# Pre-norm and modulation path reworked: sample columns handled in one batch through y, prompt feed split into six groups, first-layer slot-1 work delayed

A Trainium2 kernel in raw Bass, reviewed for correctness before it was run.

## The reference

~~~python
import jax, jax.numpy as jnp
from jax import lax
import numpy as np
D_MODEL = 1024
BATCH = 1
SEQ = 256
DEPTH = 2
DEC_BATCH = 8
DEC_SEQ = 8
PAST_LEN = 2048
PAGE_SIZE = 128
D_MIX = D_MODEL
D_ATTN = D_MIX // 2
D_HG = D_MIX // 4
D_CONV = D_MIX - D_ATTN - D_HG
HEAD_DIM = 64
N_HEADS = D_ATTN // HEAD_DIM
N_KV_HEADS = 2
D_KV = N_KV_HEADS * HEAD_DIM
WINDOW = 128
ROPE_THETA = 10000.0
HG_DV = 64
HG_HEADS = D_HG // HG_DV
HG_DK = 64
D_FORGET = HG_HEADS * HG_DK
HG_CHUNK = 64
CONV_WIDTH = 3
D_IN = D_ATTN + 2 * D_KV + 2 * D_FORGET + 2 * D_HG + 3 * D_CONV
D_FF = 2816
FFN_RES_WEIGHT = 0.5
N_SUB = 3
RMS_EPS = 1e-6
NEG_BIG = -1e30
kernel_name = 'hymba_hgrn2_swa_conv_macaron_step'
F32 = jnp.float32
def rms_norm(x, g):
    xf = x.astype(F32)
    y = xf * lax.rsqrt(jnp.mean(xf * xf, axis=-1, keepdims=True) + RMS_EPS)
    return (y * g.astype(F32)).astype(x.dtype)
def rope(x, pos):
    half = x.shape[-1] // 2
    inv = jnp.power(ROPE_THETA, -jnp.arange(half, dtype=F32) / half)
    ang = pos.astype(F32)[:, None] * inv[None, :]
    cos = jnp.cos(ang)[None, :, None, :]
    sin = jnp.sin(ang)[None, :, None, :]
    xf = x.astype(F32)
    x1, x2 = xf[..., :half], xf[..., half:]
    return jnp.concatenate([x1 * cos - x2 * sin, x2 * cos + x1 * sin], axis=-1).astype(x.dtype)
def swiglu(h, w_in, w_out):
    g, u = jnp.split(h @ w_in, 2, axis=-1)
    return (jax.nn.silu(g) * u) @ w_out
def sink_attend(q, k, v, q_pos, k_pos, sinks):
    scale = HEAD_DIM ** -0.5
    s = jnp.einsum('bnqhgd,bnkhd->bnhgqk', q, k).astype(F32) * scale
    diff = q_pos[:, :, None] - k_pos[:, None, :]
    mask = (diff >= 0) & (diff < WINDOW) & (k_pos[:, None, :] >= 0)
    s = jnp.where(mask[None, :, None, None], s, NEG_BIG)
    sink = sinks.astype(F32).reshape(N_KV_HEADS, N_HEADS // N_KV_HEADS)[None, None, :, :, None, None]
    m = jnp.maximum(jnp.max(s, axis=-1, keepdims=True), sink)
    p = jnp.exp(s - m)
    p = p / (jnp.sum(p, axis=-1, keepdims=True) + jnp.exp(sink - m))
    return jnp.einsum('bnhgqk,bnkhd->bnqhgd', p.astype(v.dtype), v)
def window_attention(q, k, v, pos0, sinks, kv_prev):
    B, T = q.shape[0], q.shape[1]
    G = N_HEADS // N_KV_HEADS
    if kv_prev is None:
        nb = T // WINDOW
        qb = q.reshape(B, nb, WINDOW, N_KV_HEADS, G, HEAD_DIM)
        kb = k.reshape(B, nb, WINDOW, N_KV_HEADS, HEAD_DIM)
        vb = v.reshape(B, nb, WINDOW, N_KV_HEADS, HEAD_DIM)
        kk = jnp.concatenate([jnp.concatenate([jnp.zeros_like(kb[:, :1]), kb[:, :-1]], axis=1), kb], axis=2)
        vv = jnp.concatenate([jnp.concatenate([jnp.zeros_like(vb[:, :1]), vb[:, :-1]], axis=1), vb], axis=2)
        q_pos = pos0 + jnp.arange(T).reshape(nb, WINDOW)
        k_pos = pos0 + (jnp.arange(nb) * WINDOW)[:, None] + jnp.arange(-WINDOW, WINDOW)[None, :]
        o = sink_attend(qb, kk, vv, q_pos, k_pos, sinks)
        keep = min(WINDOW, T)
        new_k, new_v = k[:, T - keep:], v[:, T - keep:]
    else:
        k_prev, v_prev = kv_prev
        P = k_prev.shape[1]
        k_all = jnp.concatenate([k_prev.astype(k.dtype), k], axis=1)
        v_all = jnp.concatenate([v_prev.astype(v.dtype), v], axis=1)
        q_pos = (pos0 + jnp.arange(T))[None, :]
        k_pos = (pos0 - P + jnp.arange(P + T))[None, :]
        o = sink_attend(q.reshape(B, 1, T, N_KV_HEADS, G, HEAD_DIM), k_all[:, None], v_all[:, None],
                        q_pos, k_pos, sinks)
        new_k, new_v = k_all[:, T:], v_all[:, T:]
    return o.reshape(B, T, D_ATTN), new_k, new_v
def hgrn2_chunked(q, logf, v, S0):
    B, T = q.shape[0], q.shape[1]
    L = min(HG_CHUNK, T)
    nC = -(-T // L)
    pad = nC * L - T
    padw = ((0, 0), (0, pad), (0, 0), (0, 0))
    q = jnp.pad(q, padw)
    logf = jnp.pad(logf, padw)
    v = jnp.pad(v, padw)
    k = -jnp.expm1(logf)
    def to_chunks(a):
        return a.reshape(B, nC, L, HG_HEADS, a.shape[-1]).transpose(1, 0, 3, 2, 4)
    causal = jnp.tril(jnp.ones((L, L), dtype=bool))[None, None, :, :, None]
    def step(S, inp):
        qc, lfc, kc, vc = inp
        b = jnp.cumsum(lfc, axis=2)
        diff = b[:, :, :, None, :] - b[:, :, None, :, :]
        dec = jnp.exp(jnp.where(causal, diff, NEG_BIG))
        A = jnp.einsum('bhtk,bhsk,bhtsk->bhts', qc, kc, dec)
        o = jnp.einsum('bhts,bhsv->bhtv', A, vc) + jnp.einsum('bhtk,bhkv->bhtv', qc * jnp.exp(b), S)
        bL = b[:, :, -1:, :]
        S = jnp.exp(bL[:, :, 0, :])[..., None] * S + jnp.einsum('bhsk,bhsv->bhkv', kc * jnp.exp(bL - b), vc)
        return S, o
    S, o = lax.scan(step, S0, (to_chunks(q), to_chunks(logf), to_chunks(k), to_chunks(v)))
    o = o.transpose(1, 0, 3, 2, 4).reshape(B, nC * L, HG_HEADS, HG_DV)[:, :T]
    return o, S
def short_conv(u, prev, w):
    T = u.shape[1]
    full = jnp.concatenate([prev.astype(u.dtype), u], axis=1)
    y = full[:, 0:T] * w[0]
    for j in range(1, CONV_WIDTH):
        y = y + full[:, j:j + T] * w[j]
    return y, full[:, T:]
def mixer(h, pos0, kv_prev, S0, conv_prev, lb, w_in, w_out, sinks, gnorm, cw):
    B, T = h.shape[0], h.shape[1]
    sizes = [D_ATTN, D_KV, D_KV, D_FORGET, D_FORGET, D_HG, D_HG, D_CONV, D_CONV, D_CONV]
    z = h @ w_in
    qa, ka, va, qh, fh, ih, gh, bc, cc, hc = jnp.split(z, np.cumsum(sizes)[:-1].tolist(), axis=-1)
    pos = pos0 + jnp.arange(T)
    q = rope(qa.reshape(B, T, N_HEADS, HEAD_DIM), pos)
    k = rope(ka.reshape(B, T, N_KV_HEADS, HEAD_DIM), pos)
    v = va.reshape(B, T, N_KV_HEADS, HEAD_DIM)
    o_attn, new_k, new_v = window_attention(q, k, v, pos0, sinks, kv_prev)
    lbf = lb.reshape(HG_HEADS, HG_DK).astype(F32)
    f = lbf + (1.0 - lbf) * jax.nn.sigmoid(fh.reshape(B, T, HG_HEADS, HG_DK).astype(F32))
    logf = jnp.log(f)
    o_hg, S_new = hgrn2_chunked(qh.reshape(B, T, HG_HEADS, HG_DK).astype(F32), logf,
                                ih.reshape(B, T, HG_HEADS, HG_DV).astype(F32), S0.astype(F32))
    o_hg = rms_norm(o_hg, gnorm).reshape(B, T, D_HG).astype(h.dtype) * jax.nn.silu(gh)
    y_conv, conv_new = short_conv(cc * hc, conv_prev, cw)
    y_conv = bc * y_conv
    out = jnp.concatenate([o_attn, o_hg, y_conv], axis=-1) @ w_out
    return out, new_k, new_v, S_new, conv_new
def layer(x, c, pos0, kv_prev, S0, conv_prev, lb, p):
    a_w, a_b, g_pre, g_post, f_in, f_out, m_in, m_out, sinks, gnorm, cw = p
    B = x.shape[0]
    mod = (jax.nn.silu(c) @ a_w + a_b).reshape(B, N_SUB, 3, D_MODEL)[:, :, :, None, :]
    def modulate(y, i):
        return rms_norm(y, g_pre[i]) * (1.0 + mod[:, i, 1]) + mod[:, i, 0]
    def residual(y, out, i, w):
        return y + w * mod[:, i, 2] * rms_norm(out, g_post[i])
    x = residual(x, swiglu(modulate(x, 0), f_in[0], f_out[0]), 0, FFN_RES_WEIGHT)
    mix, new_k, new_v, S_new, conv_new = mixer(modulate(x, 1), pos0, kv_prev, S0, conv_prev, lb,
                                                m_in, m_out, sinks, gnorm, cw)
    x = residual(x, mix, 1, 1.0)
    x = residual(x, swiglu(modulate(x, 2), f_in[1], f_out[1]), 2, FFN_RES_WEIGHT)
    return x, new_k, new_v, S_new, conv_new
def setup_inputs(seed: int = 0) -> dict:
    key = jax.random.key(seed)
    ks = jax.random.split(key, 24)
    def nrm(k, shape, s):
        return jax.random.normal(k, shape, F32) * s
    win_buf = min(WINDOW, PAST_LEN)
    return {
        'x_prompt': nrm(ks[0], (BATCH, SEQ, D_MODEL), 1.0),
        'x_sample': nrm(ks[1], (DEC_BATCH, DEC_SEQ, D_MODEL), 1.0),
        'cache_k_win': nrm(ks[2], (DEPTH, DEC_BATCH, win_buf, N_KV_HEADS, HEAD_DIM), 1.0),
        'cache_v_win': nrm(ks[3], (DEPTH, DEC_BATCH, win_buf, N_KV_HEADS, HEAD_DIM), 1.0),
        'state_hgrn': nrm(ks[4], (DEPTH, DEC_BATCH, HG_HEADS, HG_DK, HG_DV), 0.5),
        'state_conv': nrm(ks[5], (DEPTH, DEC_BATCH, CONV_WIDTH - 1, D_CONV), 1.0),
        'c_prompt': nrm(ks[6], (BATCH, D_MODEL), 1.0),
        'c_sample': nrm(ks[7], (DEC_BATCH, D_MODEL), 1.0),
        'ada_w': nrm(ks[8], (DEPTH, D_MODEL, N_SUB * 3 * D_MODEL), 0.5 * D_MODEL ** -0.5),
        'ada_b': nrm(ks[9], (DEPTH, N_SUB * 3 * D_MODEL), 0.01),
        'norm_pre': 1.0 + nrm(ks[10], (DEPTH, N_SUB, D_MODEL), 0.05),
        'norm_post': 1.0 + nrm(ks[11], (DEPTH, N_SUB, D_MODEL), 0.05),
        'ffn_w_in': nrm(ks[12], (DEPTH, 2, D_MODEL, 2 * D_FF), D_MODEL ** -0.5),
        'ffn_w_out': nrm(ks[13], (DEPTH, 2, D_FF, D_MODEL), D_FF ** -0.5),
        'mix_w_in': nrm(ks[14], (DEPTH, D_MODEL, D_IN), D_MODEL ** -0.5),
        'mix_w_out': nrm(ks[15], (DEPTH, D_MIX, D_MODEL), D_MIX ** -0.5),
        'attn_sinks': nrm(ks[16], (DEPTH, N_HEADS), 0.5),
        'hgrn_lower_bounds': nrm(ks[17], (DEPTH, D_FORGET), 0.5),
        'hgrn_gnorm': 1.0 + nrm(ks[18], (DEPTH, HG_DV), 0.05),
        'conv_w': nrm(ks[19], (DEPTH, CONV_WIDTH, D_CONV), CONV_WIDTH ** -0.5),
    }
def reference(x_prompt, x_sample, cache_k_win, cache_v_win, state_hgrn, state_conv, c_prompt, c_sample,
              ada_w, ada_b, norm_pre, norm_post, ffn_w_in, ffn_w_out, mix_w_in, mix_w_out,
              attn_sinks, hgrn_lower_bounds, hgrn_gnorm, conv_w):
    sm = jax.nn.softmax(hgrn_lower_bounds.astype(F32), axis=0)
    lbs = jnp.cumsum(sm, axis=0) - sm[0:1]
    yp, ys = x_prompt, x_sample
    kp_l, vp_l, sp_l, cp_l = [], [], [], []
    ks_l, vs_l, ss_l, cs_l = [], [], [], []
    for l in range(DEPTH):
        p = (ada_w[l], ada_b[l], norm_pre[l], norm_post[l], ffn_w_in[l], ffn_w_out[l],
             mix_w_in[l], mix_w_out[l], attn_sinks[l], hgrn_gnorm[l], conv_w[l])
        S0p = jnp.zeros((yp.shape[0], HG_HEADS, HG_DK, HG_DV), F32)
        cv0p = jnp.zeros((yp.shape[0], CONV_WIDTH - 1, D_CONV), yp.dtype)
        yp, k1, v1, s1, c1 = layer(yp, c_prompt, 0, None, S0p, cv0p, lbs[l], p)
        ys, k2, v2, s2, c2 = layer(ys, c_sample, PAST_LEN, (cache_k_win[l], cache_v_win[l]),
                                   state_hgrn[l], state_conv[l], lbs[l], p)
        kp_l.append(k1); vp_l.append(v1); sp_l.append(s1.astype(state_hgrn.dtype)); cp_l.append(c1)
        ks_l.append(k2); vs_l.append(v2); ss_l.append(s2.astype(state_hgrn.dtype)); cs_l.append(c2)
    new_k_win_prompt = jnp.stack(kp_l)
    new_v_win_prompt = jnp.stack(vp_l)
    new_state_hgrn_prompt = jnp.stack(sp_l)
    new_state_conv_prompt = jnp.stack(cp_l)
    new_k_win_sample = jnp.stack(ks_l)
    new_v_win_sample = jnp.stack(vs_l)
    new_state_hgrn_sample = jnp.stack(ss_l)
    new_state_conv_sample = jnp.stack(cs_l)
    return (yp, ys, new_k_win_prompt, new_v_win_prompt, new_state_hgrn_prompt, new_state_conv_prompt,
            new_k_win_sample, new_v_win_sample, new_state_hgrn_sample, new_state_conv_sample)
_drawn_inputs = setup_inputs
def setup_inputs(seed=0):
    import zlib
    import numpy as np
    out = dict(_drawn_inputs(seed))
    spreads = {}
    factors = {}
    for name, (base, spread) in spreads.items():
        noise = np.random.default_rng([zlib.crc32(name.encode()), seed]).standard_normal(out[name].shape)
        drawn = base * np.exp(spread * noise) if base else spread * noise
        out[name] = __import__('jax').numpy.asarray(drawn.astype(out[name].dtype))
    for name, factor in factors.items():
        out[name] = (out[name] * factor).astype(out[name].dtype)
    return out
~~~

## The kernel before

This version passed the check below.

Parts that the change does not touch are left out, as marked.

~~~python
from contextlib import ExitStack
import numpy as np
import concourse.bass as bass
from concourse import mybir
F32 = mybir.dt.float32
F32R = mybir.dt.float32r
ACT = mybir.ActivationFunctionType
ALU = mybir.AluOpType
AX = mybir.AxisListType
P = 128
D = 1024
KT = D // P
DEPTH = 2
TP, NB, TS = 256, 8, 8
T = TP + NB * TS
NS = 1 + NB
DFF = 2816
FT = DFF // P
NH, NKV, HD, WIN = 8, 2, 64, 128
NG = NH // NKV
PAST = 2048
THETA = 10000.0
EPS = 1e-6
NEG = -1e30
SCALE = HD ** -0.5
FMIN = 2.0 ** -63
IT_IN, IT_OUT, IT_MI, IT_MO = 11, 4, 5, 2
W_IN, W_OUT = KT * 256, (FT // 2) * 256
OFF_F0I = 0
OFF_F0O = OFF_F0I + IT_IN
OFF_MI = OFF_F0O + IT_OUT
OFF_MO = OFF_MI + IT_MI
OFF_F1I = OFF_MO + IT_MO
OFF_F1O = OFF_F1I + IT_IN
ITS = OFF_F1O + IT_OUT
PIECES = 8
CHUNKS = 9
FIRST = [[2, 3], [4, 5], [6, 7], [8, 9], [10], [11], [12], [13], [14], [15]]
FIRST_HOMES = ["ada", "C0", "ada", "C1", "ada", "C2", "ada", "C0", "ada", "C1"] + ["ada"] * 6
FFN_GAP = ["S0", "S1", "ada", "B0", "B1", "B2", "C0", "C1"]
OUT_GAP = ["P0", "P1", "P2", "P3", "ada", "S0", "S1", "P0"]
IN_TAIL = ["ada", "M", "N", "ada"]
HOMES = FIRST_HOMES + FFN_GAP + IN_TAIL + OUT_GAP + FFN_GAP + ["ada"] * 4 + FFN_GAP + IN_TAIL + OUT_GAP[:4]
AT_GAP, AT_TAIL, AT_OUT, AT_FFN = {0: 16, 2: 36, 3: 48}, (24, 56), (28, 60), {3: 44}
FRONT, BEHIND = 4, {0: 4, 1: 4, 2: 4, 3: 4, 4: 0}
WHOLE = {2: 4, 4: 7}
AHEAD = 5
LANDS = 16
HHL0, Z0, BIG0 = 5120, 5120, 14656
STAGE = {"S0": (0, 1024), "S1": (2048, 3072), "M": (0, 2560), "N": (1024, 3584),
# ... lines 51 to 54 left out
Z_F, Z_Q, Z_I, Z_K, Z_V, Z_A, Z_CC, Z_CH, Z_G, Z_B = 0, 2, 4, 6, 7, 8, 12, 14, 16, 18
NZ = 20
DIAG = -1
LEVELS = [0, 1, 2, DIAG, 3, 4, 5]
NL = len(LEVELS)
NLS = 4
CH = 64
USED = [l * ITS + o for l in range(DEPTH) for o in (OFF_F0O + IT_OUT - 1, OFF_MO + IT_MO - 1, OFF_F1O + IT_OUT - 1)]
C_ID, C_ROT, C_ONE, C_BD, C_SEL = 0, 128, 256, 384, 512
C_COS = 528
C_SIN = C_COS + T
C_MP = C_SIN + T
C_MS = C_MP + 256
C_GR = C_MS + 2 * 192
C_SQ = C_GR + NL * CH
C_RS = C_SQ + NB
NC_ = C_RS + T
R_AB, R_PRE, R_POST, R_SINK, R_SINKS, R_GN, R_CW = 0, 72, 96, 120, 128, 130, 131
NR = 137
ACT_CHAIN = 7
POOL_CHAIN = 10
SUMS = ((0, 2), (2, 4), (4, 6), (6, 7), (7, 8))
FEEDS = ((0, 1), (1, 2), (2, 4), (4, 6), (6, 8))
SEG = TP + 2 + NB * (TS + 2)
def constants():
    c = np.zeros((P, NC_), np.float32)
    i = np.arange(P)
    c[i, C_ID + i] = 1
    lo = i % HD < HD // 2
    c[(i + 32)[lo], C_ROT + i[lo]] = -1
    c[(i - 32)[~lo], C_ROT + i[~lo]] = 1
    c[:, C_ONE:C_ONE + P] = 1
    c[:, C_BD:C_BD + P] = (i[:, None] // 64 == i[None, :] // 64)
    for j in range(4):
        for s in range(NS):
            c[32 * j + s, C_SEL + s] = 1
    half = HD // 2
    inv = np.power(np.float32(THETA), -np.arange(half, dtype=np.float32) / np.float32(half)).astype(np.float32)
    pos = np.concatenate([np.arange(TP), np.tile(PAST + np.arange(TS), NB)]).astype(np.float32)
    ang = (pos[None, :] * inv[i % half][:, None]).astype(np.float32)
    c[:, C_COS:C_COS + T] = np.cos(ang)
# ... lines 96 to 112 left out
    r = np.ones(T, np.float32)
    r[0:TP:CH] = 0
    r[TP::TS] = 0
    c[:, C_RS:C_RS + T] = r
    return c
def trunk(nc, A, O):
    ctx = ExitStack()
    with ctx:
        def sb(name, shape, dt=F32):
            return ctx.enter_context(nc.sbuf_tensor(name, shape, dt))
        def sem(name):
            return ctx.enter_context(nc.semaphore(name))
        x = sb("x", [P, KT, T])
        y = sb("y", [P, KT, T])
        sq = sb("sq", [P, KT, T])
        raw = sb("raw", [P, 2, W_OUT])
        with ExitStack() as split_scope:
            WHI = split_scope.enter_context(nc.sbuf_tensor("WHI", [P, 2, W_OUT], F32R))
            WLO = split_scope.enter_context(nc.sbuf_tensor("WLO", [P, 2, W_OUT], F32R))
# ... lines 132 to 142 left out
        adp = sb("adp", [P, 512])
        mod = [sb(f"mod{g}", [P, 24, NS]) for g in "ABC"]
        rt = sb("rt", [P, T])
        rst = sb("rst", [P, T])
        rst2 = sb("rst2", [P, T])
        acc = sb("acc", [P, T])
# ... lines 149 to 151 left out
        with ExitStack() as ffn_scope:
            hmh = ffn_scope.enter_context(nc.sbuf_tensor("hmh", [P, KT, T], F32R))
            hml = ffn_scope.enter_context(nc.sbuf_tensor("hml", [P, KT, T], F32R))
            hhl = ffn_scope.enter_context(nc.sbuf_tensor("hhl", [P, FT, 2, T], F32R))
        with ExitStack() as stage_scope:
            stage = stage_scope.enter_context(nc.sbuf_tensor("stage", [P, 19200], F32))
# ... lines 158 to 163 left out
        PS = ctx.enter_context(nc.psum_tensor("PS", [P, 8, 512], F32))
# ... lines 165 to 167 left out
        yf = y[:, :, :].rearrange("p a b -> p (a b)")
        sf = sq[:, :, :].rearrange("p a b -> p (a b)")
        kk, bb, eb = yf[:, 0:640], yf[:, 640:1280], yf[:, 1280:1920]
        tail = raw[:, :, W_IN:W_OUT]
# ... lines 172 to 178 left out
        LV = big[:, 0:3840].rearrange("p (l a t) -> p l (a t)", l=6, a=2)
        DS = tail[:, :, 0:512].rearrange("p s (c a v) -> p s c a v", c=2, a=2)
# ... lines 181 to 184 left out
        SS = [w[:, :, 514:707] for w in wt]
        va = big[:, 3860:4244].rearrange("p (a b) -> p a b", a=3)
        up = big[:, 4244:4920].rearrange("p (a t) -> p a t", a=2)
        PT = yf[:, 0:2048].rearrange("p (s t) -> p s t", s=4)
        qs = tail[:, 1, 512:768].rearrange("p (b r) -> p b r", b=NB)
        PT0 = sf[:, 0:1024].rearrange("p (s t) -> p s t", s=2)
        PC = yf[:, 2048:2560]
        PN = sf[0:64, 1536:2048]
# ... lines 193 to 205 left out
        def chunk_of(n, j):
            return 3 * n + j
        def fed(n):
            return KT + len(FEEDS) * (n - 1)
        def home(p):
            if HOMES[p] == "ada":
# ... lines 212 to 233 left out
        s_hh = sem("s_hh")
        s_hl = sem("s_hl")
        s_sqp = sem("s_sqp")
        s_sqd = sem("s_sqd")
        s_acc = sem("s_acc")
        s_pst = sem("s_pst")
        s_pr = sem("s_pr")
        s_x = sem("s_x")
        s_sqx = sem("s_sqx")
        s_xst = sem("s_xst")
        s_r = sem("s_r")
        s_mt = sem("s_mt")
        s_half = sem("s_half")
        s_last = sem("s_last")
        s_ys = sem("s_ys")
        s_hmh = sem("s_hmh")
        s_hml = sem("s_hml")
        s_ms = sem("s_ms")
        s_za = sem("s_za")
        s_zd = sem("s_zd")
        s_cache = sem("s_cache")
        s_out = sem("s_out")
        s_st = sem("s_st")
        s_rt0 = sem("s_rt0")
        s_ach = sem("s_ach")
        s_dch = sem("s_dch")
        s_pch = sem("s_pch")
        s_held = sem("s_held")
        s_pch2 = sem("s_pch2")
        ev = {}
        for n in ("e f g b d0 e0 z0 ends eb kh0 kh itp it ktp kt gr am ds dss obk oev osq ost orr og oh "
                  "lv us un vm dsm s0n rot qk vtp vt sc scd ex exn pt ptd pv pvd ss ssd sex sexn spt sptd spv spvd "
                  "cv cst mixl kvo exd at lbd lbe gs sc0 ob sn rp ssd2 sd ebq dec dsr rcs rch sr").split():
            ev[n] = sem("e_" + n)
        WIN_ = A["w_in"].rearrange("l f u p n -> (l f u) p n")
        WOUT = A["w_out"].rearrange("l f u p n -> (l f u) p n")
        MIN_ = A["m_in"].rearrange("l u p n -> (l u) p n")
        MOUT = A["m_out"].rearrange("l u p n -> (l u) p n")
        ADA = A["ada_w"]
        class Chain:
            def __init__(self, eng, s, per_layer):
                self.eng, self.s, self.per, self.base, self.n = eng, s, per_layer, 0, 0
            def mark(self, ins):
                self.n += 1
                ins.then_inc(self.s, 1)
                return self.base + self.n
            def wait(self, value):
                self.eng.wait_ge(self.s, value)
            def link(self, ins):
                self.wait(self.mark(ins))
        def by_seq(t, k0, n):
            return t[:, k0:k0 + n, 1:NS].unsqueeze(3).to_broadcast([P, n, NB, TS])
        def seq(t):
            return t[:, :, TP:T].rearrange("p k (b t) -> p k b t", t=TS)
        def hold(eng):
            eng.sem_inc(s_held, 1)
        block = ctx.enter_context(nc.Block())
        @block.sync
        def _(sp):
# ... lines 293 to 359 left out
            for l in range(DEPTH):
# ... lines 361 to 400 left out
                sp.wait_ge(ev["qk"], l + 1)
                sp.dma_start(O["kp"][l], z[:, Z_K, P:TP]).then_inc(s_out, 16)
                sp.dma_start(O["ks"][l], kc[:, :, TS:WIN + TS]).then_inc(s_out, 16)
                sp.dma_start(O["vp"][l], va[:, 1, :]).then_inc(s_out, 16)
# ... lines 405 to 415 left out
        def _(pe):
# ... lines 417 to 461 left out
            def y_stats(n, bank):
                pe.wait_ge(s_acc, 4 * n + 5)
                mm(PS[:, bank, 0:T], ones, acc[:], start=True, stop=False)
                pe.wait_ge(s_last, n + 1)
                mm(PS[:, bank, 0:T], ones, sq[:, 1, :], start=False, stop=True).then_inc(s_pst, 1)
            def ffn_in(l, f, off):
                n = 3 * l + 2 * f
                def body(it, done=None, pieces=(), norm=None):
                    g = l * ITS + off + it
                    split_ready(0, g)
# ... lines 472 to 520 left out
            def gap(n, p):
# ... lines 522 to 529 left out
                if p is not None:
                    for i in range(FRONT, FRONT + BEHIND[n]):
                        partial(p + i)
            def turn(src, bank, done):
                for t in range(3):
                    for a in (0, 1):
                        w = P if t < 2 else NB * TS
                        out = PS[0:w, bank + t // 2, (t % 2) * 256 + a * P:(t % 2) * 256 + (a + 1) * P]
                        last = nc.tensor.transpose(out, src(a)[:, t * P:t * P + w], ident)
                last.then_inc(done, 1)
            def rotated(tiles):
                for n, t in enumerate(tiles):
# ... lines 542 to 548 left out
            def mixer(l):
# ... lines 550 to 740 left out
                for t in (0, 1):
                    for k in range(4, KT):
                        mm3(PS[:, t, 0:T], 0, k * 256 + t * P, hmh[:, k, :], hml[:, k, :], k == 4, False)
            pe.wait_ge(s_c, 1)
            pe.wait_ge(s_load, 16 * 4)
            x_stats(0)
            def started(slot, k):
# ... lines 748 to 750 left out
                for t in (0, 1):
                    last = mm3(PS[:, 2 * slot + t, 0:T], slot, k * 256 + t * P, hmh[:, k, :], hml[:, k, :],
                               k == 0, k == KT - 1)
                if k == KT - 1:
# ... lines 755 to 758 left out
                    pe.wait_ge(s_m0, k - 1)
                for i in (0, 1):
                    for j in range(4):
                        kt = 2 * j + i
                        last = mm(PS[32 * j:32 * j + 32, 6 + k % 2, 0:256], cT[:, kt, :],
                                  first[k][:, kt * 256:(kt + 1) * 256], start=(i == 0), stop=(i == 1))
                last.then_inc(s_p0, 1)
            conditioned(0)
            for k in range(KT):
                if k + 1 < KT:
                    conditioned(k + 1)
                pe.wait_ge(s_a0, k + 1)
                for i in (0, 1):
                    last = mm(PS[:, 6 + k % 2, 256 + NS * i:256 + NS * (i + 1)], adps[k % 2][:, i * P:(i + 1) * P], sel,
                              start=True, stop=True)
                last.then_inc(s_t0, 1)
                if k:
                    started(0, k - 1)
                if k > 2:
                    started(1, k - 3)
            started(0, KT - 1)
            for k in range(KT - 3, KT):
                started(1, k)
            for l in range(DEPTH):
                ffn_in(l, 0, OFF_F0I)
                ffn_out(l, 0, OFF_F0O)
                gap(3 * l, AT_GAP[3 * l])
                done = 2 if l == 0 else 6
                for it in range(IT_MI):
                    g = l * ITS + OFF_MI + it
                    split_ready(0, g)
                    pe.wait_ge(s_za, 5 * l + it + 1)
                    pair(0, 0, 3 * l + 1 if it == 0 else None)
                    if it == 2:
                        pe.wait_ge(s_za, 5 * l + 3)
                        pe.wait_ge(s_pr, 3 * l + 1)
                        turn(lambda a: z[:, Z_I + a, :], 4, ev["itp"])
                    if it == 3:
                        pe.wait_ge(s_za, 5 * l + 4)
                        pe.wait_ge(s_zd, 5 * l + 4)
# ... lines 799 to 804 left out
                    if it == 1:
                        turned(done)
                    split_ready(1, g)
                    pe.wait_ge(s_zd, 5 * l + it + 1)
# ... lines 809 to 813 left out
                for it in range(IT_MO):
                    g = l * ITS + OFF_MO + it
                    split_ready(0, g)
                    if it == 0:
                        pe.wait_ge(ev["mixl"], 4 * (l + 1))
                        for t in (0, 1):
                            for k in range(4):
                                last = mm3(PS[:, t, 0:T], 0, k * 256 + t * P, hmh[:, k, :], hml[:, k, :], False, k == 3)
                        last.then_inc(s_used[0], 1)
                    else:
# ... lines 824 to 834 left out
        def _(act):
            a_ = nc.scalar.activation
            ch = Chain(act, s_ach, ACT_CHAIN)
            def hi_split(slot, g, width):
                act.wait_ge(s_raw[slot], 16 * (g + 1))
                act.wait_ge(s_used[slot], g + 1)
                a_(WHI[:, slot, 0:width], raw[:, slot, 0:width], ACT.Copy).then_inc(s_hi[slot], 1)
            def ada_copy(c):
                act.wait_ge(s_part, PIECES * (c + 1) + 1)
                act.wait_ge(s_adt, c + 1)
                a_(adp[:], PS[:, 6 + c % 2, :], ACT.Copy).then_inc(s_adp, 1)
            def exp_set():
                hold(act)
                nc.scalar.preload_act_table_set("natural_log_exp_and_others")
            def silu_set():
                hold(act)
                nc.scalar.preload_act_table_set("silu_and_others")
            def rms(bank, out, done, scale, ready, value):
                act.wait_ge(ready, value)
                ch.link(a_(rt[:], PS[:, bank, 0:T], ACT.Ln, bias=EPS, scale=scale))
                a_(out, rt[:], ACT.Exp, scale=-0.5).then_inc(done, 1)
            def x_rms(n, chunk=None):
                for a, b in SUMS:
                    act.wait_ge(s_x, KT * n + b)
                    a_(sq[:, a:b, :], x[:, a:b, :], ACT.Square).then_inc(s_sqx, b - a)
                if chunk is not None:
                    ada_copy(chunk)
                rms(5, rst[:], s_r, 1.0 / D, s_xst, n + 1)
            def feed(done, m, a, b):
                for out in (hmh, sq):
                    for k in range(a, b):
                        a_(out[:, k, 0:TP], sq[:, k, 0:TP], ACT.Identity, bias=mod[m][:, 8 + k, 0:1],
                           scale=mod[m][:, 16 + k, 0:1])
                act.wait_ge(s_ms, done + 1)
                a_(hmh[:, a:b, TP:T], sq[:, a:b, TP:T], ACT.Copy).then_inc(s_hmh, 1)
            def x_norm(n, m, staged=None):
                if staged is not None:
                    act.wait_ge(s_part, staged + 2)
                if n - 1 in WHOLE:
                    act.wait_ge(ev["sr"], 1 if n == 3 else 2)
                for i, (a, b) in enumerate(FEEDS):
                    act.wait_ge(s_mt, fed(n) + i + 1)
                    feed(fed(n) + i, m, a, b)
            def y_norm(n, bank):
                rms(bank, rst2[:], s_pr, 1.0 / D, s_pst, n + 1)
            def gated(k, bank, m):
                return a_(y[:, k, 0:TP], PS[:, bank, 0:TP], ACT.Identity, scale=mod[m][:, k, 0:1])
            def squares(k, bank, pair_, m):
                n = pair_ // 4
                act.wait_ge(s_acc, pair_ + 1)
                if pair_ % 4 == 0:
                    act.wait_ge(ev["gs"], n + 2)
                if pair_ % 4 < 3:
                    a_(sq[:, 0:2, :], PS[:, bank:bank + 2, 0:T], ACT.Square).then_inc(s_sqd, 1)
                    gated(k, bank, m)
                else:
                    act.wait_ge(s_half, n + 1)
                    a_(sq[:, 0, :], PS[:, bank, 0:T], ACT.Square).then_inc(s_sqd, 1)
                    gated(k, bank, m)
                    act.wait_ge(s_used[1], USED[n] + 2)
                    a_(sq[:, 1, :], PS[:, bank + 1, 0:T], ACT.Square).then_inc(s_last, 1)
                gated(k + 1, bank + 1, m)
                return a_(y[:, k:k + 2, TP:T], PS[:, bank:bank + 2, TP:T], ACT.Copy)
            def ffn_in(l, f, off, turns):
                silu_set()
                def body(it, width):
# ... lines 901 to 909 left out
                    act.wait_ge(s_uread, i + 2)
                    a_(hh[:, it * 2:it * 2 + 2, :], hf, ACT.Copy).then_inc(s_hh, 1)
                for it in range(IT_IN):
                    body(it, W_IN if it < IT_IN - 1 else W_OUT)
# ... lines 914 to 925 left out
            def forget(l, it):
# ... lines 927 to 930 left out
                if it == 2:
                    act.wait_ge(ev["itp"], l + 1)
                    a_(vtok[:, 0:2, :], PS[:, 4, 0:512], ACT.Copy)
                    a_(vtok[0:64, 2, :], PS[0:64, 5, 0:256], ACT.Copy).then_inc(ev["it"], 1)
                    act.wait_ge(ev["d0"], 2 * l + 1)
                    a_(LV[:, 0:3, :], LV[:, 0:3, :], ACT.Exp).then_inc(ev["e0"], 1)
# ... lines 937 to 942 left out
                if it == 4:
                    act.wait_ge(ev["vtp"], l + 1)
                    a_(va[:, 0:2, :], PS[:, 5, 0:256], ACT.Copy)
                    a_(va[0:64, 2, :], PS[0:64, 5, 256:384], ACT.Copy).then_inc(ev["vt"], 1)
            def mixer(l):
                def exps(tiles, at):
                    for i, t in enumerate(tiles):
                        last = a_(t, t, ACT.Exp, bias=mx[:, at + i:at + i + 1], accum_out=den[:, at + i:at + i + 1])
                    return last
                act.wait_ge(ev["ktp"], l + 1)
                a_(ktok[:, 0:2, :], PS[:, 4, 0:512], ACT.Copy)
                a_(ktok[0:64, 2, :], PS[0:64, 5, 0:256], ACT.Copy).then_inc(ev["kt"], 1)
                act.wait_ge(ev["sex"], l + 1)
                exps([SS[n][:, g, :] for n in (0, 1) for g in (0, 1)], 16).then_inc(ev["exd"], 1)
# ... lines 957 to 960 left out
                o4 = z[:, Z_Q:Z_Q + 2, :].rearrange("p a (c t) -> p a c t", t=CH)
                a_(o4[:, :, 0:5:2, :], PS[:, 4, 0:6 * CH].rearrange("p (a c t) -> p a c t", a=2, c=3), ACT.Copy)
                a_(o4[:, :, 1:4:2, :], PS[:, 5, 0:4 * CH].rearrange("p (a c t) -> p a c t", a=2, c=2),
                   ACT.Copy).then_inc(ev["oev"], 1)
                act.wait_ge(ev["ex"], 3 * l + 3)
                exps([SC0[:, h, :] for h in range(4)], 0)
                act.wait_ge(ev["oev"], 2 * (l + 1))
                a_(z[:, Z_I:Z_I + 2, :], z[:, Z_Q:Z_Q + 2, :], ACT.Square).then_inc(ev["osq"], 1)
                act.wait_ge(ev["pt"], 4 * l + 1)
                a_(PC, PS[:, 0, :], ACT.Copy)
                a_(PN, PS[0:64, 1, :], ACT.Copy).then_inc(ev["ptd"], 1)
                exps([SC0[:, h, :] for h in range(4, 8)], 4).then_inc(ev["exd"], 1)
                act.wait_ge(s_part, AT_TAIL[l] + 4)
                act.wait_ge(ev["cv"], l + 1)
                a_(hmh[:, 6:8, :], z[:, Z_CC:Z_CC + 2, :], ACT.Copy).then_inc(ev["cst"], 1)
                act.wait_ge(ev["ost"], l + 1)
                ch.link(a_(z[:, Z_I:Z_I + 2, :], PS[:, 4:6, 0:T], ACT.Ln, bias=EPS, scale=1.0 / HD))
                a_(z[:, Z_I:Z_I + 2, :], z[:, Z_I:Z_I + 2, :], ACT.Exp, scale=-0.5).then_inc(ev["orr"], 1)
                act.wait_ge(ev["pt"], 4 * l + 2)
                a_(PT[:, 0:2, :], PS[:, 0:2, :], ACT.Copy).then_inc(ev["ptd"], 1)
                act.wait_ge(ev["pv"], 3 * l + 1)
                for a in range(4):
                    last = a_(hmh[:, a, TP:T].rearrange("p (b t) -> p b t", t=TS),
                              PS[:, 6, 0:256].rearrange("p (b a t) -> p a b t", a=4, t=TS)[:, a], ACT.Copy)
                last.then_inc(ev["pvd"], 1)
                act.wait_ge(ev["pt"], 4 * l + 3)
                a_(PT[:, 2:4, :], PS[:, 2:4, :], ACT.Copy).then_inc(ev["ptd"], 1)
                act.wait_ge(ev["pt"], 4 * l + 4)
                a_(PT0, PS[:, 4:6, :], ACT.Copy).then_inc(ev["ptd"], 1)
                act.wait_ge(ev["og"], l + 1)
                a_(hmh[:, 4:6, :], z[:, Z_Q:Z_Q + 2, :], ACT.Copy).then_inc(ev["oh"], 1)
                for blk, bank in ((1, 6), (0, 2)):
                    act.wait_ge(ev["pv"], 3 * l + 3 - blk)
                    a_(hmh[:, 0:4, blk * P:(blk + 1) * P], PS[:, bank, :].rearrange("p (a t) -> p a t", a=4),
                       ACT.Copy).then_inc(ev["pvd"], 1)
            act.wait_ge(s_load, 16 * 4)
            act.wait_ge(ev["kvo"], 1)
# ... lines 998 to 1003 left out
            for k in range(KT):
                a_(sq[:, k, :], x[:, k, :], ACT.Square).then_inc(s_sqx, 1)
            hi_split(0, 0, W_IN)
            act.wait_ge(s_xst, 1)
            a_(rt[:], PS[:, 5, 0:T], ACT.Ln, bias=EPS, scale=1.0 / D).then_inc(s_rt0, 1)
            act.wait_ge(s_rt0, 1)
            a_(rst[:], rt[:], ACT.Exp, scale=-0.5).then_inc(s_r, 1)
            def first_copy(k):
                act.wait_ge(s_p0, k + 1)
                if k > 1:
                    act.wait_ge(s_t0, k - 1)
                a_(adps[k % 2], PS[:, 6 + k % 2, 0:256], ACT.Copy).then_inc(s_a0, 1)
            first_copy(0)
            for k in range(KT):
                if k + 1 < KT:
                    first_copy(k + 1)
                act.wait_ge(s_mt, k + 1)
                act.wait_ge(s_m0, k + 1)
                feed(k, 2, k, k + 1)
                if k == 1:
                    hi_split(1, 0, W_IN)
            for l in range(DEPTH):
                ch.base, ch.n = l * ACT_CHAIN, 0
                if l:
                    x_norm(3 * l, 2, AT_GAP[2] + 1)
                ffn_in(l, 0, OFF_F0I, {8: 5} if l else {AHEAD - 1: 0, 10: 1})
                ffn_out(l, 0, OFF_F0O, 3 * l)
                y_norm(3 * l, 5)
                hi_split(1, l * ITS + OFF_MI, W_IN)
                x_rms(3 * l + 1)
                x_norm(3 * l + 1, 0, AT_GAP[3 * l] + 1)
                for it in range(IT_MI):
                    g = l * ITS + OFF_MI + it
                    if 4 * it == Z_G:
                        silu_set()
                    act.wait_ge(s_used[0], g + 2)
                    a_(z[:, 4 * it:4 * it + 2, :], PS[:, 0:2, 0:T],
                       {Z_F: ACT.Exp, Z_G: ACT.Silu}.get(4 * it, ACT.Copy),
                       scale=-1.0 if 4 * it == Z_F else 1.0).then_inc(s_za, 1)
                    hi_split(0, g + 1, W_IN)
                    if it == 0:
# ... lines 1045 to 1077 left out
        def _(dve):
# ... lines 1079 to 1085 left out
            def mod_out(pair_):
                dve.wait_ge(s_adt, pair_ + 2)
                src = PS[:, 6 + pair_ % 2, :].rearrange("p (i g s) -> p g i s", i=4, g=4)
                for h in (0, 1):
                    c = 2 * pair_ + h
                    out = mod[c // 3 % 3][:, 8 * (c % 3):8 * (c % 3) + 8, :].rearrange("p (g i) s -> p g i s", i=4)
                    b = par2[:, c // CHUNKS, R_AB + 8 * (c % CHUNKS):R_AB + 8 * (c % CHUNKS) + 8]\
                        .rearrange("p (g i) -> p g i", i=4).unsqueeze(3).to_broadcast([P, 2, 4, NS])
                    tt(out, src[:, 2 * h:2 * h + 2, :, 0:NS], b, ALU.add).then_inc(s_mod, 1)
            def ready(c):
                dve.wait_ge(s_mod, c + 2)
            def gate_ready(m, sub, weight):
                g = mod[m][:, 0:KT, :]
                post = par[:, R_POST + KT * sub:R_POST + KT * (sub + 1)]
                ch.link(stt(g, g, weight, post.unsqueeze(2).to_broadcast([P, KT, NS]), ALU.mult, ALU.mult))
            def scale_ready(m, params):
                sc = mod[m][:, 16:24, :]
                pre = params[:, R_PRE + KT * m:R_PRE + KT * (m + 1)]
                return stt(sc, sc, 1.0, pre.unsqueeze(2).to_broadcast([P, KT, NS]), ALU.add, ALU.mult)
            def normed(a, b):
                tt(sq[:, a:b, :], x[:, a:b, :], rst[:].unsqueeze(1).to_broadcast([P, b - a, T]),
                   ALU.mult).then_inc(s_mt, 1)
            def samples(a, b):
                return sq[:, a:b, TP:T].rearrange("p k (b t) -> p k b t", t=TS)
            def shifted(done, m, a, b):
                dve.wait_ge(s_mt, done + 1)
                ch.link(tt(samples(a, b), samples(a, b), by_seq(mod[m], 16 + a, b - a), ALU.mult))
                tt(samples(a, b), samples(a, b), by_seq(mod[m], 8 + a, b - a), ALU.add).then_inc(s_ms, 1)
            def low(done, a, b):
                dve.wait_ge(s_hmh, done + 1)
                dve.wait_ge(s_ms, done + 1)
                tt(hml[:, a:b, :], sq[:, a:b, :], hmh[:, a:b, :].bitcast(F32), ALU.subtract).then_inc(s_hml, b - a)
            def whole(n, m, layer):
                mod_out(WHOLE[n])
                dve.wait_ge(s_mod, 2 * WHOLE[n] + 3)
                scale_ready(m, par2[:, layer, :]).then_inc(ev["sr"], 1)
            def x_norm(n, m):
                if n - 1 in WHOLE:
                    dve.wait_ge(ev["sr"], 1 if n == 3 else 2)
                dve.wait_ge(s_r, n + 1)
                normed(*FEEDS[0])
                normed(*FEEDS[1])
                shifted(fed(n), m, *FEEDS[0])
                shifted(fed(n) + 1, m, *FEEDS[1])
                for i in range(len(FEEDS)):
                    if i + 2 < len(FEEDS):
                        normed(*FEEDS[i + 2])
                    low(fed(n) + i, *FEEDS[i])
                    if i + 2 < len(FEEDS):
                        shifted(fed(n) + i + 2, m, *FEEDS[i + 2])
            def first_norm():
                lo_split(0, 0, W_IN)
                dve.wait_ge(s_r, 1)
                normed(0, 1)
                pair_ = par2[:, DEPTH - 1, :]
                for k in range(KT):
                    dve.wait_ge(s_t0, k + 1)
                    out = mod[2][:, 8 + k:24:8, :]
                    ch2.link(tt(out, PS[:, 6 + k % 2, 256:256 + 2 * NS].rearrange("p (j s) -> p j s", j=2),
                                pair_[:, R_AB + 56 + k:R_AB + 72:8].unsqueeze(2).to_broadcast([P, 2, NS]), ALU.add))
                    sc = mod[2][:, 16 + k, :]
                    stt(sc, sc, 1.0, pair_[:, R_PRE + 16 + k:R_PRE + 17 + k].to_broadcast([P, NS]),
                        ALU.add, ALU.mult).then_inc(s_m0, 1)
                    dve.wait_ge(s_m0, k + 1)
                    shifted(k, 2, k, k + 1)
                    if k + 1 < KT:
                        normed(k + 1, k + 2)
                    low(k, k, k + 1)
                    if k == 1:
                        lo_split(1, 0, W_IN)
            def y_norm(n):
                dve.wait_ge(s_pr, n + 1)
                dve.wait_ge(s_sqp, 4 * n + 5)
                dve.wait_ge(s_ys, 4 * (n + 1))
                done = {}
                def term(i):
                    a, b = SUMS[i]
                    done[i] = ch.mark(tt(y[:, a:b, :], y[:, a:b, :], rst2[:].unsqueeze(1).to_broadcast([P, b - a, T]),
                                         ALU.mult))
                term(0)
                for i, (a, b) in enumerate(SUMS):
                    if i + 1 < len(SUMS):
                        term(i + 1)
                    ch.wait(done[i])
                    tt(x[:, a:b, :], x[:, a:b, :], y[:, a:b, :], ALU.add).then_inc(s_x, b - a)
            def add_squares(pair_):
                dve.wait_ge(s_sqd, pair_ + 1)
                dve.wait_ge(s_acc, pair_ + 1)
                if pair_ % 4 == 3:
                    tt(acc[:], acc[:], sq[:, 0, :], ALU.add).then_inc(s_acc, 1)
                    return
                ch.link(tt(acc[:], acc[:], sq[:, 0, :], ALU.add))
                tt(acc[:], acc[:], sq[:, 1, :], ALU.add).then_inc(s_acc, 1)
            def ffn_in(l, f, off, turns):
                def body(it, width):
# ... lines 1181 to 1221 left out
            def forget(l, it):
                zf = z[:, Z_F:Z_F + 2, :]
                zq1 = z[:, Z_Q:Z_Q + 2, :].rearrange("p a t -> p (a t)")
                if it == 0:
                    dve.wait_ge(s_za, 5 * l + 2)
                    ch.link(ts(zf, zf, 1.0, None, ALU.add))
                    ch.link(v.reciprocal(zf, zf))
                    for a in (0, 1):
                        last = ts(zf[:, a, :], zf[:, a, :], lbc[:, 1, a:a + 1], lbc[:, 0, a:a + 1],
                                  ALU.mult, ALU.add)
                    ch.link(last)
                    ts(kk, zf.rearrange("p a t -> p (a t)"), -1.0, 1.0, ALU.mult, ALU.add)
                    ts(zf, zf, FMIN, None, ALU.max).then_inc(ev["f"], 1)
                if it == 1:
                    dve.wait_ge(s_late, 32)
                    dve.wait_ge(ev["g"], l + 1)
                    for a in (0, 1):
                        last = v.tensor_tensor_scan(bb[:, a * T:(a + 1) * T], rset, zf[:, a, :], 0.0,
                                                    ALU.mult, ALU.add)
                    last.then_inc(ev["b"], 1)
                    dve.wait_ge(ev["b"], l + 1)
# ... lines 1243 to 1262 left out
                if it == 3:
                    dve.wait_ge(ev["eb"], l + 1)
                    e3 = eb.rearrange("p (a t) -> p a t", a=2)
                    v.tensor_copy(dec[:, :, 0:4], e3[:, :, CH - 1:TP:CH])
                    v.tensor_copy(dec[:, :, 4:12], e3[:, :, TP + TS - 1:T:TS]).then_inc(ev["dec"], 1)
            def sines(l, r):
                w = 2 if r < 2 else 1
# ... lines 1270 to 1272 left out
                tt(tail[:, r % 2, 0:w * T].rearrange("p (n t) -> p n t", n=w), PS[:, 4:4 + w, 0:T],
                   sinT.unsqueeze(1).to_broadcast([P, w, T]), ALU.mult).then_inc(ev["sn"], 1)
            def mixer(l):
                def masked(n):
# ... lines 1277 to 1283 left out
                def unit(u):
                    dve.wait_ge(ev["us"], 6 * l + u + 1)
                    if u < 2:
                        stt(SS[u][:, :, 0:192], PS[:, 6, 0:384].rearrange("p (g k) -> p g k", g=2), SCALE,
                            msks, ALU.mult, ALU.add).then_inc(ev["un"], 1)
                    else:
                        n, s = (u - 2) // 2, (u - 2) % 2
                        stt(SC1[n][:, s, :, 0:256], PS[:, 6, :].rearrange("p (t k) -> p t k", t=2), SCALE,
                            mskp.unsqueeze(1).to_broadcast([P, 2, 256]), ALU.mult, ALU.add).then_inc(ev["un"], 1)
                def top(n):
                    dve.wait_ge(ev["un"], 6 * l + 2 * n + 4)
# ... lines 1295 to 1349 left out
                o = z[:, Z_Q:Z_Q + 2, TP:T]
                tt(o, o, PS[:, 6, 0:128].rearrange("p (a t) -> p a t", a=2), ALU.add).then_inc(ev["oev"], 1)
                dve.wait_ge(ev["exd"], 4 * l + 3)
                d = den[:, 12:16]
# ... lines 1354 to 1375 left out
                tt(seq(hml[:, 0:4, :]), PS[:, 6, 0:256].rearrange("p (b a t) -> p a b t", a=4, t=TS),
                   seq(hmh[:, 0:4, :].bitcast(F32)), ALU.subtract).then_inc(ev["mixl"], 1)
                dve.wait_ge(ev["oh"], l + 1)
                dve.wait_ge(ev["og"], l + 1)
                tt(hml[:, 4:6, :], zo, hmh[:, 4:6, :].bitcast(F32), ALU.subtract).then_inc(ev["mixl"], 1)
                for blk, bank in ((1, 6), (0, 2)):
                    dve.wait_ge(ev["pvd"], 3 * l + 3 - blk)
# ... lines 1383 to 1467 left out
        def _(pool):
# ... lines 1469 to 1477 left out
            def gates(n, m, pairs):
                for i in pairs:
                    pool.wait_ge(s_sqp, 4 * n + i + 2)
                    ys = y[:, 2 * i:2 * i + 2, TP:T].rearrange("p k (b t) -> p k b t", t=TS)
                    tt(ys, ys, by_seq(mod[m], 2 * i, 2), ALU.mult).then_inc(s_ys, 1)
            def conv(l):
                zc, zh, zb = (z[:, a:a + 2, :] for a in (Z_CC, Z_CH, Z_B))
# ... lines 1485 to 1511 left out
            for l in range(DEPTH):
# ... lines 1513 to 1522 left out
                for r, (t0, t1, step) in enumerate(((Z_K, Z_A + 1, 2), (Z_A + 1, Z_A + 3, 1), (Z_A + 3, Z_A + 4, 1))):
# ... lines 1524 to 1528 left out
                    tt(zr, zr, tail[:, r % 2, 0:w * T].rearrange("p (n t) -> p n t", n=w),
                       ALU.add).then_inc(ev["rp"], 1)
                    if r == 0:
                        pool.wait_ge(ev["ends"], l + 1)
# ... lines 1533 to 1535 left out
                g_.tensor_copy(qs.rearrange("p b (a t) -> p a b t", t=TS),
                               z[:, Z_A:Z_A + 4, TP:T].rearrange("p k (b t) -> p k b t", t=TS)).then_inc(ev["qk"], 1)
                pool.wait_ge(ev["dec"], l + 1)
                tt(eb, eb, z[:, Z_Q:Z_Q + 2, :].rearrange("p a t -> p (a t)"), ALU.mult).then_inc(ev["ebq"], 1)
# ... lines 1540 to 1561 left out
def laid_out(i):
# ... lines 1563 to 1605 left out
    par[:, :, R_GN] = np.tile(i["hgrn_gnorm"], (1, 2))
# ... lines 1607 to 1616 left out
OUTS = {
# ... lines 1618 to 1633 left out
def kernel(**inputs):
# ... lines 1635 to 1638 left out
    A = {k: nc.dram_tensor("in_" + k, a.shape, F32, kind="ExternalInput").ap() for k, a in arrays.items()}
    O = {k: nc.dram_tensor("out_" + k, s, F32, kind="ExternalOutput").ap() for k, s in OUTS.items()}
# ... lines 1641 to 1644 left out
~~~

## The change

The change shortens the path from a finished residual to the next sub-layer's normalised, modulated input. DVE now handles all sample columns of the eight k-tiles together, using the sample columns of `y` as scratch, and starts the scale multiply while the RMS factor is still being computed. ACT modulates the prompt columns once, in place in `sq`, then makes one copy to `hmh` that rounds prompt and samples together. The last feed group is split in two so that PE gets its final tiles sooner, and in the first layer the slot-1 weight split and its matmuls move two k-steps later.

~~~diff
--- before.py
+++ after.py
@@ -73,9 +73,9 @@
 NR = 137
 ACT_CHAIN = 7
 POOL_CHAIN = 10
 SUMS = ((0, 2), (2, 4), (4, 6), (6, 7), (7, 8))
-FEEDS = ((0, 1), (1, 2), (2, 4), (4, 6), (6, 8))
+FEEDS = ((0, 1), (1, 2), (2, 4), (4, 6), (6, 7), (7, 8))
 SEG = TP + 2 + NB * (TS + 2)
 def constants():
     c = np.zeros((P, NC_), np.float32)
     i = np.arange(P)
@@ -248,8 +248,9 @@
         s_ys = sem("s_ys")
         s_hmh = sem("s_hmh")
         s_hml = sem("s_hml")
         s_ms = sem("s_ms")
+        s_fd = sem("s_fd")
         s_za = sem("s_za")
         s_zd = sem("s_zd")
         s_cache = sem("s_cache")
         s_out = sem("s_out")
@@ -773,12 +774,12 @@
                               start=True, stop=True)
                 last.then_inc(s_t0, 1)
                 if k:
                     started(0, k - 1)
-                if k > 2:
-                    started(1, k - 3)
+                if k > 4:
+                    started(1, k - 5)
             started(0, KT - 1)
-            for k in range(KT - 3, KT):
+            for k in range(KT - 5, KT):
                 started(1, k)
             for l in range(DEPTH):
                 ffn_in(l, 0, OFF_F0I)
                 ffn_out(l, 0, OFF_F0O)
@@ -859,23 +860,24 @@
                     a_(sq[:, a:b, :], x[:, a:b, :], ACT.Square).then_inc(s_sqx, b - a)
                 if chunk is not None:
                     ada_copy(chunk)
                 rms(5, rst[:], s_r, 1.0 / D, s_xst, n + 1)
-            def feed(done, m, a, b):
-                for out in (hmh, sq):
-                    for k in range(a, b):
-                        a_(out[:, k, 0:TP], sq[:, k, 0:TP], ACT.Identity, bias=mod[m][:, 8 + k, 0:1],
-                           scale=mod[m][:, 16 + k, 0:1])
-                act.wait_ge(s_ms, done + 1)
-                a_(hmh[:, a:b, TP:T], sq[:, a:b, TP:T], ACT.Copy).then_inc(s_hmh, 1)
+            def feed(done, m, a, b, samples):
+                for k in range(a, b):
+                    last = a_(sq[:, k, 0:TP], sq[:, k, 0:TP], ACT.Identity, bias=mod[m][:, 8 + k, 0:1],
+                              scale=mod[m][:, 16 + k, 0:1])
+                last.then_inc(s_fd, 1)
+                act.wait_ge(s_fd, done + 1)
+                act.wait_ge(s_ms, samples)
+                a_(hmh[:, a:b, :], sq[:, a:b, :], ACT.Copy).then_inc(s_hmh, 1)
             def x_norm(n, m, staged=None):
                 if staged is not None:
                     act.wait_ge(s_part, staged + 2)
                 if n - 1 in WHOLE:
                     act.wait_ge(ev["sr"], 1 if n == 3 else 2)
                 for i, (a, b) in enumerate(FEEDS):
                     act.wait_ge(s_mt, fed(n) + i + 1)
-                    feed(fed(n) + i, m, a, b)
+                    feed(fed(n) + i, m, a, b, KT + n)
             def y_norm(n, bank):
                 rms(bank, rst2[:], s_pr, 1.0 / D, s_pst, n + 1)
             def gated(k, bank, m):
                 return a_(y[:, k, 0:TP], PS[:, bank, 0:TP], ACT.Identity, scale=mod[m][:, k, 0:1])
@@ -1018,10 +1020,10 @@
                 if k + 1 < KT:
                     first_copy(k + 1)
                 act.wait_ge(s_mt, k + 1)
                 act.wait_ge(s_m0, k + 1)
-                feed(k, 2, k, k + 1)
-                if k == 1:
+                feed(k, 2, k, k + 1, k + 1)
+                if k == 3:
                     hi_split(1, 0, W_IN)
             for l in range(DEPTH):
                 ch.base, ch.n = l * ACT_CHAIN, 0
                 if l:
@@ -1104,36 +1106,42 @@
                 return stt(sc, sc, 1.0, pre.unsqueeze(2).to_broadcast([P, KT, NS]), ALU.add, ALU.mult)
             def normed(a, b):
                 tt(sq[:, a:b, :], x[:, a:b, :], rst[:].unsqueeze(1).to_broadcast([P, b - a, T]),
                    ALU.mult).then_inc(s_mt, 1)
+            def prompt(a, b):
+                tt(sq[:, a:b, 0:TP], x[:, a:b, 0:TP], rst[:, 0:TP].unsqueeze(1).to_broadcast([P, b - a, TP]),
+                   ALU.mult).then_inc(s_mt, 1)
             def samples(a, b):
                 return sq[:, a:b, TP:T].rearrange("p k (b t) -> p k b t", t=TS)
             def shifted(done, m, a, b):
                 dve.wait_ge(s_mt, done + 1)
                 ch.link(tt(samples(a, b), samples(a, b), by_seq(mod[m], 16 + a, b - a), ALU.mult))
                 tt(samples(a, b), samples(a, b), by_seq(mod[m], 8 + a, b - a), ALU.add).then_inc(s_ms, 1)
             def low(done, a, b):
                 dve.wait_ge(s_hmh, done + 1)
-                dve.wait_ge(s_ms, done + 1)
                 tt(hml[:, a:b, :], sq[:, a:b, :], hmh[:, a:b, :].bitcast(F32), ALU.subtract).then_inc(s_hml, b - a)
             def whole(n, m, layer):
                 mod_out(WHOLE[n])
                 dve.wait_ge(s_mod, 2 * WHOLE[n] + 3)
                 scale_ready(m, par2[:, layer, :]).then_inc(ev["sr"], 1)
             def x_norm(n, m):
                 if n - 1 in WHOLE:
                     dve.wait_ge(ev["sr"], 1 if n == 3 else 2)
+                ys = y[:, :, TP:T]
+                scaled = ch.mark(tt(ys.rearrange("p k (b t) -> p k b t", t=TS), seq(x), by_seq(mod[m], 16, KT), ALU.mult))
                 dve.wait_ge(s_r, n + 1)
-                normed(*FEEDS[0])
-                normed(*FEEDS[1])
-                shifted(fed(n), m, *FEEDS[0])
-                shifted(fed(n) + 1, m, *FEEDS[1])
-                for i in range(len(FEEDS)):
-                    if i + 2 < len(FEEDS):
-                        normed(*FEEDS[i + 2])
+                prompt(*FEEDS[0])
+                prompt(*FEEDS[1])
+                ch.wait(scaled)
+                ch.link(tt(ys, ys, rst[:, TP:T].unsqueeze(1).to_broadcast([P, KT, NB * TS]), ALU.mult))
+                tt(seq(sq), ys.rearrange("p k (b t) -> p k b t", t=TS), by_seq(mod[m], 8, KT), ALU.add).then_inc(s_ms, 1)
+                prompt(*FEEDS[2])
+                low(fed(n), *FEEDS[0])
+                low(fed(n) + 1, *FEEDS[1])
+                for i in range(2, len(FEEDS)):
+                    if i + 1 < len(FEEDS):
+                        prompt(*FEEDS[i + 1])
                     low(fed(n) + i, *FEEDS[i])
-                    if i + 2 < len(FEEDS):
-                        shifted(fed(n) + i + 2, m, *FEEDS[i + 2])
             def first_norm():
                 lo_split(0, 0, W_IN)
                 dve.wait_ge(s_r, 1)
                 normed(0, 1)
@@ -1150,9 +1158,9 @@
                     shifted(k, 2, k, k + 1)
                     if k + 1 < KT:
                         normed(k + 1, k + 2)
                     low(k, k, k + 1)
-                    if k == 1:
+                    if k == 3:
                         lo_split(1, 0, W_IN)
             def y_norm(n):
                 dve.wait_ge(s_pr, n + 1)
                 dve.wait_ge(s_sqp, 4 * n + 5)
~~~

## The check

The check is the build for the chip, then a run in the instruction-level simulator with its race detector on. The run must end, and the outputs must be finite and agree with the reference within bounds. The ways it can end:

A. it passes
B. a data race: two accesses to the same memory (SBUF, PSUM or DRAM) that nothing orders, a PSUM bank conflict among them
C. a semaphore race: a wait that different increments can meet, or an increment or clear that is not ordered with a wait and can change what the wait sees
D. deadlock or hang: instructions wait on each other for ever, whether the build finds the cycle, the simulator stops, or the run times out
E. NaN or inf turns up in an output or on the way
F. wrong values: finite, but they differ from the reference by more than the check allows
G. a read of memory that was never written or still holds another tile's data, or an access out of bounds
H. the build refuses the kernel: no space, an operand or instruction that the hardware rules do not allow, or a check of the builder such as low-precision accumulation
I. the chip stops the program with an error

## The review, before the run

**Least trusted: the new early read of x in DVE `x_norm`.**
- The old code touched `x` only after `dve.wait_ge(s_r, n + 1)`. That wait covered x: ACT's `x_rms` waits `s_x` up to `KT * n + 8` before the squares that lead to `s_r`.
- The new `scaled = ch.mark(tt(ys..., seq(x), by_seq(mod[m], 16, KT), ALU.mult))` stands before that wait. It reads the sample columns of all eight k-tiles.
- Their last writer is DVE's own `y_norm(n-1)`: `tt(x[:, a:b, :], x[:, a:b, :], y[:, a:b, :], ALU.add).then_inc(s_x, b - a)`.
- With five SUMS groups the tail of `y_norm` runs term(4), wait term 3, add x[6:7], wait term 4, add x[7:8]. Waiting for term 4 proves the adds up to x[4:6]. Nothing shown proves x[6:7] or x[7:8].
- Same-engine order is not enough for a read after a write. The Trainium skill's VectorE page says the drain between DVE ops does not make this safe. The kernel agrees: it puts `ch.link`, `ch.wait` or an own-semaphore wait before many such reads, and this change adds `s_fd` for ACT's own case.
- For n = 3 and 5 the gap closes. `whole` waits `s_adt`, which follows `ada_copy`, which ACT issues after waiting for all of `s_x`; the `sr` wait comes after that.
- For n = 1, 2 and 4 no such wait is visible. The DVE main loop is left out. A `lo_split` there would wait on ACT's `hi_split`, which for n = 1 and 4 precedes `x_rms`, so it would not order x. Only a hidden wait or explicit drain that covers those adds, such as a `ch.link` or an `s_x` wait, would save it.

**y as scratch.**
- `y_norm` has already waited `s_sqp`, `s_ys` and its terms. The kernel already has a write after DVE's own read (`ts(kk, zf...)`, then `ts(zf, zf, FMIN...)`), but there the second op also reads what it overwrites.
- `ch.wait(scaled)` and `ch.link` order the three steps on `ys`.
- ACT passes `s_ms`, raised by the last reader of `ys`, before it can reach later writes of y. Safe against those later writes.

**Semaphore counts.**
- `s_mt`: 8 from `first_norm`, then 6 per `x_norm`. `fed(n)` is 8 + 6(n-1), so the waits match.
- `s_ms`: 8 from `shifted`, then one per `x_norm`. `KT + n` gives 9 at n = 1, which matches.
- `s_fd` and `s_hmh`: one each per feed, waited at `done + 1`. `s_hml` still totals 8 per norm.
- The DVE chain now takes two marks per norm instead of five. `shifted` uses it in `first_norm`, so it looks like a running count.

**sq and hmh.**
- `low` lost its `s_ms` wait. The order now runs DVE samples, `s_ms`, ACT copy, `s_hmh`, DVE, which is sound by transitivity.
- `s_fd` orders ACT's in-place Identity before its copy. Writes to sq still follow `s_r`, hence PE's statistics.
- The staged-piece guard `s_part` still comes before the first write to hmh.

**Deadlock.**
- DVE issues prompts 0 and 1, the samples and prompt 2 before `low(0)`. After that each prompt is one group ahead, so ACT always has input.
- At k = 5, PE's first slot-1 start needs the split done after feed 3 and low 3. Those need only PE's transposes through k = 3. The ranges cover slot-1 tiles 0..2, then 3..7.

**Shapes and numerics.**
- `by_seq(..., KT)` is [P, 8, 8, 8], matching `seq(x)`.
- `(x*scale)*rst + shift` only reorders the rounding.
- hmh is still rounded to F32R by ACT, and `low` subtracts the same sq.

Chances: A 0.34, B 0.57, C 0.01, D 0.03, E 0.005, F 0.02, G 0.01, H 0.01, I 0.005.

Forecast: B.

## The result

The version failed with a data race.

~~~text
RaceCondition: Single-core race (core 0)
READ(x) without proper synchronization with prior op WRITE(x) which is DVE instruction #138, but this READ is only synchronized with DVE instructions through #137.
Prior Instruction I-10600 : DVE TensorTensor wait:S[s_dch]>=18 out=[dt.float32@x_set+1920:[[2560, 128], [1, 320]]] in=[dt.float32@x_set+1920:[[2560, 128], [1, 320]], dt.float32@y_set+1920:[[2560, 128], [1, 320]]] op=AluOpType.add  update:S[s_x]++1
Current Instruction I-10605 : DVE TensorTensor out=[dt.float32@y_set+256:[[2560, 128], [320, 8], [1, 64]]] in=[dt.float32@x_set+256:[[2560, 128], [320, 8], [1, 64]], dt.float32@modA_set+145:[[216, 128], [9, 8], [1, 8], [0, 8]]] op=AluOpType.mult  update:S[s_dch]++1
~~~

## The repair

A later version passed the same check. Against the failing version:

~~~diff
--- before.py
+++ after.py
@@ -1121,18 +1121,19 @@
                 tt(hml[:, a:b, :], sq[:, a:b, :], hmh[:, a:b, :].bitcast(F32), ALU.subtract).then_inc(s_hml, b - a)
             def whole(n, m, layer):
                 mod_out(WHOLE[n])
                 dve.wait_ge(s_mod, 2 * WHOLE[n] + 3)
                 scale_ready(m, par2[:, layer, :]).then_inc(ev["sr"], 1)
             def x_norm(n, m):
                 if n - 1 in WHOLE:
                     dve.wait_ge(ev["sr"], 1 if n == 3 else 2)
                 ys = y[:, :, TP:T]
+                dve.wait_ge(s_x, KT * (n + 1))
                 scaled = ch.mark(tt(ys.rearrange("p k (b t) -> p k b t", t=TS), seq(x), by_seq(mod[m], 16, KT), ALU.mult))
                 dve.wait_ge(s_r, n + 1)
                 prompt(*FEEDS[0])
                 prompt(*FEEDS[1])
                 ch.wait(scaled)
                 ch.link(tt(ys, ys, rst[:, TP:T].unsqueeze(1).to_broadcast([P, KT, NB * TS]), ALU.mult))
                 tt(seq(sq), ys.rearrange("p k (b t) -> p k b t", t=TS), by_seq(mod[m], 8, KT), ALU.add).then_inc(s_ms, 1)
                 prompt(*FEEDS[2])
                 low(fed(n), *FEEDS[0])
~~~

## Why

**The fault.** The change moved DVE's first read of `x` in `x_norm` ahead of the wait that used to cover it:

`scaled = ch.mark(tt(ys.rearrange("p k (b t) -> p k b t", t=TS), seq(x), by_seq(mod[m], 16, KT), ALU.mult))`

This line now stands before `dve.wait_ge(s_r, n + 1)`. In the old body every read of `x` came after that wait. The wait covered the residual adds indirectly: ACT's `x_rms` waits `s_x` up to `KT * n + 8` before its squares, and the squares lead through PE's statistics to `s_r`.

**Order of events.** With five SUMS groups, the tail of DVE's `y_norm` runs in this order:

1. `term(4)`, marked on `s_dch`.
2. Wait for term 3's mark, then add `x[6:7]`.
3. Wait for term 4's mark, then add `x[7:8]`.

The strongest own-engine wait in this tail is for term 4. It proves everything through `term(4)`, including the adds up to `x[4:6]`. It does not prove the two adds that come after `term(4)`.

The message fits step by step:
- The prior write starts at `x_set+1920`, which is 6 × 320, so it is the add into `x[6:7]`. Its wait `S[s_dch]>=18` is term 3's mark.
- The DVE instruction before it in code order is `term(4)`. That matches "only synchronized with DVE instructions through #137" against #138.
- The read starts at `x_set+256`, takes 64 columns in each of eight tiles of pitch 320, and carries no wait. In tile 6 it covers 2176 to 2239, inside the write's 1920 to 2239.
- The add into `x[7:8]` is issued later still, so it is no better proven. The message names only the earlier of the two.

**Which trip.** `modA_set+145` is 16 × 9 + 1 in `mod[0]`, so m = 0. ACT's calls give m = 0 to norms 3l + 1, that is n = 1 or 4. By y_norm(3) the visible marks alone exceed 18: 8 from `shifted` in `first_norm`, plus 15 from three earlier `y_norm` calls. The trip is therefore n = 1, after `y_norm(0)`, provided `s_dch` is never cleared. Part of the DVE loop is left out, so this rests on the visible marks.

**The repair.** It adds one line, `dve.wait_ge(s_x, KT * (n + 1))`, directly before the early multiply. Each add increments `s_x` by `b - a` on completion. The value equals ACT's last wait in `x_rms`, `KT * n + 8`. The adds of `y_norm(0)` to `y_norm(n - 1)` supply `KT * n` of it, so the other `KT` must be raised in lines left out. If those raise no more than `KT`, the wait is met only when all five adds have finished.

This is a cure, not a silencing. It waits on the completion of the adds whose output the multiply reads from `x`. The multiply still comes before the `s_r` wait, so it can still run ahead of the RMS factor.

**Not involved.** The repair leaves all the rest of the change as it was, and that version passed:
- the six FEEDS groups;
- `s_fd` and the single copy into `hmh`;
- the `s_ms` wait dropped from `low`;
- `y` as scratch, with the `s_x` wait in place;
- the later slot-1 start.

**Not settled.** The report names one pair and one trip. Whether n = 2 and n = 4 would have been reported as well is not shown. Nor is it shown whether n = 3 and n = 5 were already ordered through `ev["sr"]`. The repair's wait is unconditional and covers all of them.

## On a chip

The hazard is real in kind: the Trainium skill's page "VectorE: DVE Perf Modes" says the drain between DVE ops does not make a same-engine read-after-write safe, and reports stale tails measured on trn2. Harm here is doubtful: the add into `x[7:8]` lies between the reported write and the read, and one intervening DVE op removed the measured staleness, while the read reaches tile 7 only after 448 earlier elements per partition. No chip run of this kernel is shown (not run).

## The review in hindsight

The review named the cause and the right letter. The deciding step was counting how far the waits in `y_norm` reach: "Waiting for term 4 proves the adds up to x[4:6]. Nothing shown proves x[6:7] or x[7:8]." The tool's "#138" against "through #137" is that boundary. It also saw that the only hope was a hidden wait or explicit drain that covers those adds; the report shows none sufficed on that trip, and the repair adds the `s_x` wait.

One step went further than its evidence. The review says "For n = 3 and 5 the gap closes", because `ada_copy` follows ACT's `s_x` waits. That needs `x_rms` to be called with a `chunk` for those norms. The only visible call, `x_rms(3 * l + 1)`, passes none, so this should have been marked as resting on lines left out. It did not affect the forecast.

## What to carry to other kernels

When an instruction is hoisted above a wait, list everything that wait proved, including what it proved indirectly through other engines, and find a replacement for each item that the hoisted instruction depends on. For a producer on the same engine, find the last instruction that any remaining wait proves complete; in a software-pipelined loop the final one or two writes often lie beyond it. Program order on VectorE does not close that gap: wait on the producers' own completion semaphore at its full count.
